# A change to a kernel

A Trainium2 kernel in Tile. Each change is traced through the code before it is run; then its result is given, and at the end why.

## The inputs

From the reference program:

~~~python
D_MODEL = 1024
BATCH = 1
SEQ = 512
DEPTH = 2
HEAD_DIM = 64
EPS = 1e-6
LRU_WIDTH = D_MODEL // 2
LRU_BLOCKS = 8
LRU_BLOCK = LRU_WIDTH // LRU_BLOCKS
LRU_CONV = 4
LRU_C = 8.0
SB_HEADS = 8
SB_WIDTH = SB_HEADS * HEAD_DIM
Q_BLOCK = 128
N_EVEN_SPLITS = 5
SWA_HEADS = D_MODEL // HEAD_DIM
SWA_KV_HEADS = 4
SWA_GROUP = SWA_HEADS // SWA_KV_HEADS
WINDOW = 128
D_FF = 2816
FFN_CONV = 3
N_EVEN = (DEPTH + 1) // 2
N_ODD = DEPTH // 2
N_MIXERS = 2
N_A = (DEPTH + 1) // 2
N_B = DEPTH // 2
N_SUB = 3
FFN_RES = 0.5
MLA_HEADS = 16
Q_LORA = 384
KV_LORA = 256
QK_NOPE = 64
QK_ROPE = 32
V_HEAD = 64
ROPE_THETA = 10000.0
DIL_GROUPS = ((128, 1), (512, 4), (2048, 16))
N_GROUPS = 3
DIL_HEADS = 16
DIL_HEAD_DIM = 64
DIL_BLOCK = 128
DIL_WIDTH = DIL_HEADS * DIL_HEAD_DIM
N_BUCKETS = 32
MAX_DISTANCE = 2048
_drawn_inputs = setup_inputs
def setup_inputs(seed=0):
    out = dict(first_inputs(seed))
    for name, value in second_inputs(seed + 1).items():
        if name != "x":
            out[name + "_2"] = value
    return out
def setup_inputs(seed=0):
    import zlib
    import numpy as np
    out = dict(_drawn_inputs(seed))
    spreads = {}
    factors = {'norm_mix_g': 8.0,
     'norm_ffn_g': 6.512,
     'ev_conv_b': 3.673,
     'ev_ba': 8.0,
     'ev_bx': 8.0,
     'ev_qn_g': 8.0,
     'ev_kn_g': 8.0,
     'od_qn_g': 8.0,
     'od_kn_g': 8.0,
     'od_sinks': 60.288,
     'ffn_conv_b': 8.0,
     'mla_q_norm_2': 64.0,
     'mla_kv_norm_2': 26.176,
     'norm_pre_2': 8.0,
     'norm_post_2': 8.0,
     'b_mod_2': 8.0,
     'ffn_w_gate_2': 3.416,
     'ffn_w_up_2': 3.176,
     'ffn_w_down_2': 3.186,
     'mla_w_in_2': 3.182,
     'mla_w_q_up_2': 3.504,
     'mla_w_kv_up_2': 3.199,
     'mla_w_o_2': 3.22,
     'dil_w_in_2': 3.238,
     'dil_w_o_2': 3.248,
     'rel_bias_2': 36.19}
    for name, (base, spread) in spreads.items():
        noise = np.random.default_rng([zlib.crc32(name.encode()), seed]).standard_normal(out[name].shape)
        drawn = base * np.exp(spread * noise) if base else spread * noise
        out[name] = __import__('jax').numpy.asarray(drawn.astype(out[name].dtype))
    for name, factor in factors.items():
        out[name] = (out[name] * factor).astype(out[name].dtype)
    return out
~~~

## The kernel

This version passes the check below. Parts that the changes do not touch are left out, as marked.

~~~python
from contextlib import ExitStack
import numpy as np
import concourse.bass as bass
import concourse.tile as tile
from concourse import mybir
F32 = mybir.dt.float32
F32R = mybir.dt.float32r
I32 = mybir.dt.int32
AF = mybir.ActivationFunctionType
ALU = mybir.AluOpType
PSUM = bass.MemoryType.PSUM
DRAM = bass.MemoryType.DRAM
SEQ, D, FF = 512, 1024, 2816
NB = D // 128
NFF = FF // 128
FF_PARTS = ((0, 6), (6, 4), (10, 6), (16, 6))
OUT_PARTS = ((0, 4), (4, 4))
EPS = 1e-6
NEG = -1e30
END_AFTER = (0, 2, 3, 5)
HALVES = (slice(0, 256), slice(256, 512))
FULL = slice(0, 512)
SLOTS = dict(h=16, y=8, o=12, v=8, t=12)
BANKS = dict(A=3, B=2, C=2, D=1)
NRAW = 3
NHL = 4
F1 = ("ffn_w_gate", "ffn_w_up", "ffn_w_down")
F2 = ("ffn_w_gate_2", "ffn_w_up_2", "ffn_w_down_2")
WIDE = [(0, 4, 0, 256), (4, 4, 0, 256)]
HEAD_G = ("ev_qn_g", "ev_kn_g", "od_qn_g", "od_kn_g")
def tok_block(t):
    return lambda z: z[:, t * 128:(t + 1) * 128]
def tok_mod4(c):
    return lambda z: z.rearrange("p (m c) -> p c m", c=4)[:, c, :]
class Net:
    def __init__(self, ctx, tc, a):
        self.tc, self.nc, self.a = tc, tc.nc, a
        pool = lambda name, **k: ctx.enter_context(tc.tile_pool(name=name, bufs=1, **k))
        self.const, self.S, self.W, self.small = pool("const"), pool("s"), pool("w"), pool("small")
        self.psp = pool("psp", space=PSUM)
        self.dram = pool("dram", space=DRAM)
        self.queue, self.work = [], []
        self.n_dma = self.n_work = self.n_used = self.n_ring = 0
        self.raw, self.parts = {}, {}
        self.mod, self.gs, self.pg = {}, {}, {}
        self.flip = 0
        self.last_silu = None
    def s(self, tag, name, dt=F32):
        return self.S.tile([128, 512], dt, tag=tag, name=name, bufs=SLOTS[tag])
    def s1(self, name, bufs, n=256):
        return self.S.tile([128, n], F32, tag=name, name=name, bufs=bufs)
    def tiny(self, tag, n, bufs=2, dt=F32):
        return self.small.tile([128, n], dt, tag=tag, name=tag, bufs=bufs)
    def ps(self, tag):
        return self.psp.tile([128, 512], F32, tag=tag, name="ps" + tag, bufs=BANKS[tag])
    def act(self, out, in_, func=AF.Copy, **k):
        return self.nc.scalar.activation(out=out, in_=in_, func=func, **k)
    def stt(self, out, in0, scalar, in1, op0=ALU.mult, op1=ALU.mult):
        self.nc.vector.scalar_tensor_tensor(out=out, in0=in0, scalar=scalar, in1=in1, op0=op0, op1=op1)
    def tt(self, out, in0, in1, op=ALU.mult, eng=None):
        (eng or self.nc.vector).tensor_tensor(out=out, in0=in0, in1=in1, op=op)
    def ts(self, out, in0, s1, s2=None, op0=ALU.mult, op1=None):
        k = {} if op1 is None else dict(op1=op1)
        self.nc.vector.tensor_scalar(out=out, in0=in0, scalar1=s1, scalar2=s2, op0=op0, **k)
    def copy(self, out, in_):
        self.nc.vector.tensor_copy(out=out, in_=in_)
    def mm(self, out, lhsT, rhs, start=True, stop=True, **k):
        self.nc.tensor.matmul(out=out, lhsT=lhsT, rhs=rhs, start=start, stop=stop, **k)
    def mm3(self, out, w, a, start, stop):
        self.mm(out, w[0], a[0], start, False)
        self.mm(out, w[0], a[1], False, False)
        self.mm(out, w[1], a[0], False, stop)
    def split(self, hi, lo, src):
        self.act(hi, src)
        self.tt(lo, src, hi, ALU.subtract)
    def hsplit(self, tag, src):
        hi, lo = self.s(tag, "hi", F32R), self.s(tag, "lo", F32R)
        self.split(hi, lo, src)
        return hi, lo
    def table(self, name, after=None):
        ins = self.nc.scalar.preload_act_table_set(name)
        self.after(ins, after)
        return ins
    def after(self, ins, prev):
        if prev is not None:
            self.tc.add_manual_dep(ins.ins, prev.ins.name, mybir.DependencyInfo(
                mybir.DependencyClass.NoSync, mybir.DependencyReason.DATA), reason="order")
    def plan_w(self, name, idx, k0, kt, c0, n, split=None, parts=None, use=True):
        ap = self.a[name]
        for i in idx:
            ap = ap[i]
        ap = ap.rearrange("(j p) n -> p j n", p=128)[:, k0:k0 + kt, c0:c0 + n]
        parts = parts or [(0, kt, c, 128) for c in range(0, n, 128)]
        self.queue.append(dict(ap=ap, kt=kt, n=n, split=split, parts=parts))
        i = len(self.queue) - 1
        if use:
            self.use(*[(i, p) for p in range(len(parts))])
        return i
    def use(self, *pieces):
        self.work += pieces
    def plan_vec(self, sub, vec):
        out = []
        src = self.ada_src[sub].rearrange("(j p) n -> p j n", p=128)
        for h in range(2):
            c0 = (self.ada_col[sub] + vec) * D + h * 512
            out += [dict(ap=src[:, 4 * m:4 * m + 4, c0:c0 + 512], kt=4, n=512, ada=(sub, vec, h, m)) for m in range(2)]
        return out
    def spread(self, ada, q0, w0, head, tail):
        pieces, chunks = self.work[w0:], self.queue[q0:]
        del self.work[w0:], self.queue[q0:]
        n, done, new = max(1, len(pieces) - tail - head), 0, {}
        for k, (i, p) in enumerate(pieces):
            if i not in new:
                new[i] = len(self.queue)
                self.queue.append(chunks[i - q0])
            self.work.append((new[i], p))
            want = min(len(ada), max(0, k + 1 - head) * len(ada) // n)
            for c in ada[done:want]:
                self.queue.append(c)
                self.work.append((len(self.queue) - 1, None))
            done = want
        return new
    def _dma(self, i):
        c = self.queue[i]
        t = self.W.tile([128, 2048], F32, tag="raw", name="raw", bufs=NRAW)
        v = t[:, :c["kt"] * c["n"]].rearrange("p (k n) -> p k n", k=c["kt"])
        self.nc.sync.dma_start(out=v, in_=c["ap"])
        self.raw[i] = v
    def _piece(self, i, part):
        c = self.queue[i]
        raw = self.raw[i]
        if part is None:
            if "first" in c:
                self._first(raw, *c["first"])
            else:
                self._ada(raw, *c["ada"])
            return
        if self.in_ring(i, part):
            hi = self.W.tile([128, 1024], F32R, tag="whi", name="whi", bufs=NHL)
            lo = self.W.tile([128, 1024], F32R, tag="wlo", name="wlo", bufs=NHL)
        else:
            hi, lo = self.s("v", "whi", F32R), self.s("t", "wlo", F32R)
        if c["split"]:
            self.parts[i, part] = c["split"](raw, hi, lo, part)
            return
        k0, kt, c0, n = c["parts"][part][:4]
        h = hi[:, :kt * n].rearrange("p (k n) -> p k n", k=kt)
        l = lo[:, :kt * n].rearrange("p (k n) -> p k n", k=kt)
        r = raw[:, k0:k0 + kt, c0:c0 + n]
        self.split(h, l, r)
        self.parts[i, part] = (h, l)
    def in_ring(self, i, part):
        p = self.queue[i].get("parts")
        return part is not None and (self.queue[i]["split"] is not None or len(p[part]) == 4)
    def _ahead(self, n_hl=NHL):
        while self.n_work < len(self.work):
            i, part = self.work[self.n_work]
            ring = self.in_ring(i, part)
            if ring and self.n_ring >= self.n_used + n_hl or part is not None and n_hl == 0:
                break
            while self.n_dma < min(len(self.queue), i + NRAW):
                self._dma(self.n_dma)
                self.n_dma += 1
            self._piece(i, part)
            self.n_work += 1
            self.n_ring += ring
    def piece(self):
        key = self.order.pop(0)
        self.n_used += self.in_ring(*key)
        self._ahead()
        return self.parts.pop(key)
    def start(self):
        self.order = [w for w in self.work if w[1] is not None]
        self._ahead(0)
    def _ada(self, raw, sub, vec, h, m):
        sc = self.silu_c[0 if sub < 4 else 1]
        if m == 0:
            self.ada_acc = self.s1("ada", 1, 512)
        acc = self.ada_acc
        for k in range(4):
            col = sc[:, 4 * m + k:4 * m + k + 1]
            if m == 0 and k == 0:
                self.ts(acc, raw[:, 0, :], col)
            else:
                self.stt(acc, raw[:, k, :], col, acc, ALU.mult, ALU.add)
        if m == 0:
            return
        ps = self.ps("C")
        for g in range(4):
            self.mm(ps[32 * g:32 * g + 32, :128], self.ones[:, :32], acc[:, g * 128:(g + 1) * 128])
        row = self.small.tile([128, 128], F32, tag="adarow", name="adarow", bufs=1)
        self.copy(row, ps[:, :128])
        self.mm(ps[:, 128:256].rearrange("p (r g) -> p r g", g=4), row, self.ident.rearrange("p (g r) -> p r g", g=4))
        if sub not in self.mod:
            self.mod[sub] = self.tiny("mod", 24, bufs=3)
        md = self.mod[sub]
        o = vec * 8 + h * 4
        b0 = self.colbase["ada_b" if sub < 4 else "b_mod_2"] + self.ada_bias[sub] + o
        self.tt(md[:, o:o + 4], ps[:, 128:132], self.cols[:, b0:b0 + 4], ALU.add)
        if h == 0:
            return
        if vec == 1:
            self.scaled_gain(sub)
        if vec == 2 and sub >= 4:
            g = self.tiny("pg", 8, bufs=2)
            c0 = self.colbase["norm_post_2"] + (sub - 4) * 8
            self.stt(g, md[:, 16:24], 1.0 if (sub - 4) % 3 == 1 else 0.5, self.cols[:, c0:c0 + 8])
            self.pg[sub] = g
    def plan_first(self, sub):
        src = self.ada_src[sub].rearrange("(j p) n -> p j n", p=128)
        c0 = self.ada_col[sub] * D
        for k in range(NB):
            ap = src[:, k, c0:c0 + 2 * D].rearrange("p (g n) -> p g n", g=4)
            self.queue.append(dict(ap=ap, kt=4, n=512, first=(sub, k)))
            self.work.append((len(self.queue) - 1, None))
    def _first(self, raw, sub, k):
        sc = self.silu_c[0 if sub < 4 else 1]
        if k == 0:
            self.first_sc = self.s("y", "first_sc").rearrange("p (k m) -> p k m", k=16)
            self.copy(self.first_sc[:, :8, :], sc.unsqueeze(2).to_broadcast([128, 8, 32]))
            self.first_ps = self.ps("D")
        ps = self.first_ps
        for g in range(4):
            self.mm(ps[32 * g:32 * g + 32, :], self.first_sc[:, k, :], raw[:, g, :], k == 0, k == NB - 1)
        if k < NB - 1:
            return
        row, out = self.s("y", "first_row"), self.ps("B")
        self.copy(row, ps)
        for i in range(4):
            sl = slice(i * 128, (i + 1) * 128)
            self.mm(out[:, sl].rearrange("p (r g) -> p r g", g=4), row[:, sl],
                    self.ident.rearrange("p (g r) -> p r g", g=4))
        md = self.mod[sub] = self.tiny("mod", 24, bufs=3)
        b0 = self.colbase["ada_b" if sub < 4 else "b_mod_2"] + self.ada_bias[sub]
        by = lambda t: t.rearrange("p (g i) -> p i g", g=4)
        self.tt(by(md[:, :16]), out.rearrange("p (i c) -> p i c", i=4)[:, :, :4], by(self.cols[:, b0:b0 + 16]), ALU.add)
        self.scaled_gain(sub)
    def scaled_gain(self, sub):
        g = self.gs[sub] = self.tiny("gs", 8, bufs=2)
        self.stt(g, self.mod[sub][:, 8:16], 1.0, self.norm_g(sub), ALU.add, ALU.mult)
    def norm_g(self, sub):
        if sub < 4:
            c0 = self.colbase["norm_ffn_g" if sub % 2 else "norm_mix_g"] + sub // 2 * 8
        else:
            c0 = self.colbase["norm_pre_2"] + (sub - 4) * 8
        return self.cols[:, c0:c0 + 8]
    def col(self, name, i=0):
        c = self.colbase[name] + i
        return self.cols[:, c:c + 1]
    def cload(self, tag, name, n=512):
        t = self.s(tag, name)
        self.nc.scalar.dma_start(out=t[:, :n], in_=self.a[name])
        return t
    def setup(self):
        nc, a, cn = self.nc, self.a, self.const
        self.ident = cn.tile([128, 128], F32, name="ident")
        vecs = [("c", 8), ("c_2", 8), ("ada_b", 96), ("norm_mix_g", 16), ("norm_ffn_g", 16), ("b_mod_2", 144),
                ("norm_pre_2", 48), ("norm_post_2", 48), ("ev_conv_w", 16), ("ev_conv_b", 4), ("ev_ba", 4),
                ("ev_bx", 4), ("ev_lam", 4), ("ffn_conv_w", 132), ("ffn_conv_b", 44), ("mla_q_norm_2", 3),
                ("mla_kv_norm_2", 2)]
# ... lines 261 to 264 left out
        self.cols = cn.tile([128, n], F32, name="cols")
        stage = [self.s("t", "stage") for _ in range((n + 127) // 128)]
        for k, (name, r) in enumerate(vecs):
            t = a[name]
            if len(t.shape) == 2:
                t = t.rearrange("a b -> (a b)")
            elif len(t.shape) == 3:
                t = t.rearrange("a b c -> (a b c)")
            t = t.rearrange("(r p) -> r p", p=128)
            done = 0
            while done < r:
                i, o = divmod(self.colbase[name] + done, 128)
                m = min(r - done, 128 - o)
                (nc.gpsimd if i else nc.scalar).dma_start(out=stage[i][o:o + m, :128], in_=t[done:done + m])
                done += m
            if k == 1:
                nc.scalar.dma_start(out=self.ident, in_=a["k_ident"])
        for name in HEAD_G:
            i, o = divmod(self.colbase[name], 128)
            nc.gpsimd.dma_start(out=stage[i][o:o + 1, :128].rearrange("p (h d) -> p h d", h=2),
                                in_=a[name].unsqueeze(1).to_broadcast([1, 2, 64]))
        for name in ("blk2", "ntri", "nones", "later", "rev"):
            t = cn.tile([128, 128], F32, name=name)
            nc.gpsimd.dma_start(out=t, in_=a["k_" + name])
            setattr(self, name, t)
        self.ones = cn.tile([128, 128], F32, name="ones")
        nc.vector.memset(self.ones, 1.0)
        self.stage = stage
        self.columns(0)
        silu = cn.tile([128, 16], F32, name="silu_c")
        self.act(silu, self.cols[:, :16], AF.Silu)
        self.silu_c = [silu[:, :8], silu[:, 8:]]
        self.ada_src, self.ada_col, self.ada_bias = {}, {}, {}
        for sub in range(10):
            if sub < 4:
                self.ada_src[sub], self.ada_col[sub] = a["ada_w"][sub // 2], 3 * (sub % 2)
                self.ada_bias[sub] = sub * 24
            else:
                self.ada_src[sub], self.ada_col[sub] = a["w_mod_2"][(sub - 4) // 3], 3 * ((sub - 4) % 3)
                self.ada_bias[sub] = (sub - 4) * 24
    def columns(self, i):
        r = min(128, self.cols.shape[1] - 128 * i)
        ps = self.ps("C")
        self.nc.tensor.transpose(out=ps[:, :r], in_=self.stage[i][:r, :128], identity=self.ident[:r, :r])
        self.copy(self.cols[:, 128 * i:128 * i + r], ps[:, :r])
    def load_x(self):
        self.x = [self.const.tile([128, 512], F32, name=f"x{j}") for j in range(NB)]
        self.new_acc()
        for t in range(4):
# ... lines 314 to 316 left out
            for g in range(2):
                ps = self.ps("A")
                for i in range(4):
                    self.nc.tensor.transpose(out=ps[:, i * 128:(i + 1) * 128], in_=xin[g][:, i * 128:(i + 1) * 128],
                                             identity=self.ident)
                for i in range(4):
                    j = g * 4 + i
                    src, dst = ps[:, i * 128:(i + 1) * 128], self.x[j][:, t * 128:(t + 1) * 128]
                    if i % 2:
                        self.act(dst, src)
                    else:
                        self.copy(dst, src)
            if t % 2:
                for j in range(NB):
                    self.add_square(t // 2, self.x[j][:, HALVES[t // 2]])
    def store_x(self, half):
        for t in (2 * half, 2 * half + 1):
            for g in range(2):
                ps = self.ps("BC"[g])
                for i in range(4):
                    j = g * 4 + i
                    self.nc.tensor.transpose(out=ps[:, i * 128:(i + 1) * 128],
                                             in_=self.x[j][:, t * 128:(t + 1) * 128], identity=self.ident)
                o = self.s("t", "xout")
                if g:
                    self.act(o, ps)
                else:
                    self.copy(o, ps)
                self.nc.sync.dma_start(out=self.a["out"][0, t * 128:(t + 1) * 128, g * 512:(g + 1) * 512], in_=o)
    def new_acc(self):
        self.acc = [None, None]
    def add_square(self, half, src, bank=None):
        first = self.acc[half] is None
        if bank:
            sq = self.s1("sq", 4)
            self.act(sq, src, AF.Square)
            if first:
                self.acc[half] = self.ps(bank)
            self.sum_features(self.acc[half], sq, first)
        elif first:
            self.acc[half] = self.s1(f"acc{half}", 1)
            self.act(self.acc[half], src, AF.Square)
        else:
            sq = self.s1("sq", 4)
            self.act(sq, src, AF.Square)
            self.tt(self.acc[half], self.acc[half], sq, ALU.add)
    def sum_features(self, ps, sq, first):
        for t in range(2):
            sl = slice(t * 128, (t + 1) * 128)
            self.mm(ps[:, sl], sq[:, sl], self.ones, first and t == 0, True, skip_group_check=True)
    def rstd(self, acc, n=D):
        ps = acc
        if acc.shape[-1] == 256:
            ps = self.ps("C")
            self.sum_features(ps, acc, True)
        m, y, w = self.tiny("rm", 2), self.tiny("ry", 2), self.tiny("rw", 2)
        self.ts(m, ps[:, 0:256:128], 1.0 / n, EPS, ALU.mult, ALU.add)
        self.ts(y.bitcast(I32), m.bitcast(I32), 1, None, ALU.logical_shift_right)
        self.ts(y.bitcast(I32), y.bitcast(I32), -1, 0x5F3759DF, ALU.mult, ALU.add)
        for _ in range(3):
            self.stt(w, m, -0.5, y)
            self.tt(w, w, y)
            self.stt(y, w, 1.5, y, ALU.add, ALU.mult)
        for t in range(2):
            d = self.s1("diag", 2, 128)
            self.ts(d, self.ident, y[:, t:t + 1])
            self.mm(ps[:, 256 + t * 128:256 + (t + 1) * 128], self.ones, d, False, True, skip_group_check=True)
        return ps[:, 256:512]
    def modulate(self, sub, half, rb=None):
        if half == 0:
            self.h = ([self.s("h", f"hh{j}", F32R) for j in range(NB)], [self.s("h", f"hl{j}", F32R) for j in range(NB)])
        gs, md, sl = self.gs[sub], self.mod[sub], HALVES[half]
        rb = self.rstd(self.acc[half]) if rb is None else rb
        for j in range(NB):
            u = self.s1("u", 3)
            hh, hl = self.h[0][j][:, sl], self.h[1][j][:, sl]
            self.stt(u, self.x[j][:, sl], gs[:, j:j + 1], rb)
            self.act(hh, u, AF.Identity, bias=md[:, j:j + 1])
            self.stt(hl, u, md[:, j:j + 1], hh, ALU.add, ALU.subtract)
    def proj(self, out, w, acts, kts=range(NB), sl=FULL):
        for i, k in enumerate(kts):
            self.mm3(out[:, sl], (w[0][:, i, :], w[1][:, i, :]), (acts[0][k][:, sl], acts[1][k][:, sl]),
                     i == 0, i == len(kts) - 1)
    def proj_halves(self, outs, acts, kts=range(NB)):
        ws = [self.piece() for _ in outs]
        for sl in HALVES:
            for out, w in zip(outs, ws):
                self.proj(out, w, acts, kts, sl)
    def proj_next(self, tag, acts, kts=range(NB)):
        ps = self.ps(tag)
        self.proj(ps, self.piece(), acts, kts)
        return ps
    def value_half(self, p, ws, acts, tb, tag, ptag):
        kts = [(k0 + i, w[0][:, i, :], w[1][:, i, :]) for k0, w in ws for i in range(w[0].shape[1])]
        ps = self.ps(ptag)
        for i in range(2):
            cut = tb(2 * p + i)
            o = ps[:, i * 256:(i + 1) * 256]
            for n, (k, wh, wl) in enumerate(kts):
                h, l = cut(acts[0][k]), cut(acts[1][k])
                self.mm(o, h, wh, n == 0, False)
                self.mm(o, h, wl, False, False)
                self.mm(o, l, wh, False, n == len(kts) - 1)
        v = self.s(tag, "v")
        self.act(v, ps)
        return [v[:, :256], v[:, 256:]]
    def values_from(self, ws, acts, tb=tok_block, tag="v", ptag="A"):
        return [v for p in range(2) for v in self.value_half(p, ws, acts, tb, tag, ptag)]
    def values(self, acts, tb=tok_block, tag="v", ptag="A"):
        w0 = self.piece()
        w1 = self.piece()
        return self.values_from([(0, w0), (4, w1)], acts, tb, tag, ptag)
    def pair_and_values(self, acts):
        outs = [self.ps("A"), self.ps("A")]
        w = [self.piece() for _ in range(4)]
        v = []
        for p, sl in enumerate(HALVES):
            for i in range(2):
                self.proj(outs[i], w[i], acts, sl=sl)
            v += self.value_half(p, [(0, w[2]), (4, w[3])], acts, tok_block, "v", "B")
        return outs, v
    def plan_out(self, name, idx, k0, kt, last):
        if not last:
            for c in range(4):
                self.plan_w(name, idx, k0, kt, c * 256, 256)
            return
        if kt > 4:
            for c in range(4):
                self.plan_w(name, idx, k0, 4, c * 256, 256, parts=[(0, 4, i * 128, 128, True) for i in range(2)])
            k0, kt = k0 + 4, kt - 4
        n = 1024 // kt
        for c in range(0, D, n):
            self.plan_w(name, idx, k0, kt, c, n, parts=[(0, kt, 0, n)])
    def last_pieces(self, kt):
        out = [[] for _ in range(NB)]
        k0 = 0
        if kt > 4:
            for j in range(NB):
                out[j].append((0, self.piece()))
            k0 = 4
        m = 8 // (kt - k0)
        for q in range(NB // m):
            w = self.piece()
            for i in range(m):
                out[q * m + i].append((k0, (w[0][:, :, i * 128:(i + 1) * 128], w[1][:, :, i * 128:(i + 1) * 128])))
        return out
    def out_part(self, sub, acts, kts, mode, perm=None, nxt=None):
        if mode != "last":
            for j in range(NB):
                ps = self.proj_next("A", acts, kts)
# ... lines 467 to 485 left out
    def finish_block(self, sub, j, ps, sl, mode):
# ... lines 487 to 497 left out
        if mode == "last":
            self.add_square(sl.start // 256, y, None)
    def end_half(self, sub, half, nxt):
        sl = HALVES[half]
        if sub >= 4:
# ... lines 503 to 520 left out
        self.modulate(nxt, half, rb)
    def mixer_out(self, sub, o, nxt, ytag="o", order=lambda t: t):
        if sub >= 4:
            self.y = [self.s(ytag, f"y{j}") for j in range(NB)]
        acts = ([], [])
        for k in range(NB):
            tag = "h" if k < 4 else "v"
            hi, lo = self.s(tag, "hi", F32R), self.s(tag, "lo", F32R)
            self.split(order(hi), order(lo), o[k])
            acts[0].append(hi)
            acts[1].append(lo)
        self.out_part(sub, acts, range(0, 4), "first")
        self.out_part(sub, acts, range(4, 8), "last", nxt=nxt)
    def plan_ffn(self, names, idx):
        for k0, kt in FF_PARTS:
            for c in range(k0, k0 + kt, 2):
                g = self.plan_w(names[0], idx, 0, NB, c * 128, 256, use=False)
                u = self.plan_w(names[1], idx, 0, NB, c * 128, 256, use=False)
                self.use((g, 0), (u, 0), (g, 1), (u, 1))
            self.plan_out(names[2], idx, k0, kt, k0 + kt == NFF)
    def ffn(self, sub, nxt, conv=None):
        if sub >= 4:
            self.y = [self.s("y", f"y{j}") for j in range(NB)]
        for k0, kt in FF_PARTS:
# ... lines 545 to 567 left out
    def rsqrt_tile(self, ss, n):
        m, y, w = self.s("t", "rsm"), self.s("t", "rsy"), self.s("t", "rsw")
        self.ts(m, ss, 1.0 / n, EPS, ALU.mult, ALU.add)
        self.act(y, m, AF.Ln)
        self.act(y, y, AF.Exp, scale=-0.5)
        self.stt(w, m, -0.5, y)
        self.tt(w, w, y)
        self.stt(y, w, 1.5, y, ALU.add, ALU.mult)
        return y
    def head_rstd(self, ps):
        sq = self.s("t", "hsq")
        self.act(sq, ps, AF.Square)
        ss = self.ps("C")
        self.mm(ss, self.blk2, sq)
        return self.rsqrt_tile(ss, 64)
    def kz_tiles(self, tag):
        out = []
        for e in range(2):
            t = self.s(tag, "kz")
            self.nc.gpsimd.memset(t[64 * (1 - e):64 * (1 - e) + 64, :], 0.0)
            out.append(t)
        return out
    def transpose4(self, blocks, perm=None, tag="t"):
        ps, t, n = self.ps("C"), self.s(tag, "pt"), 128 * len(blocks)
        for i, b in enumerate(blocks):
            self.nc.tensor.transpose(out=ps[:, i * 128:(i + 1) * 128], in_=b,
                                     identity=self.ident if perm is None else perm)
        self.flip ^= 1
        if self.flip:
            self.act(t[:, :n], ps[:, :n])
        else:
            self.copy(t[:, :n], ps[:, :n])
        return t
    def add_max(self, out, ps, bias, m):
        self.nc.vector.tensor_tensor_reduce(out=out, in0=ps, in1=bias, scale=1.0, scalar=-3e38, op0=ALU.add,
                                            op1=ALU.max, accum_out=m)
    def plan_even(self):
        w = lambda c, **k: self.plan_w("ev_w_in", (0,), 0, NB, c, 256, **k)
        for c in (0, 256, 512, 768):
            w(c)
        for c in range(2):
            w(2048 + 256 * c, parts=WIDE)
            q, k = w(1024 + 256 * c, use=False), w(1536 + 256 * c, use=False)
            self.use((q, 0), (k, 0), (q, 1), (k, 1))
        for k0, kt in OUT_PARTS:
            self.plan_out("ev_w_out", (0,), k0, kt, k0 > 0)
    def lru_rate(self):
        lam = self.cols[:, self.colbase["ev_lam"]:self.colbase["ev_lam"] + 4]
        e, t, s2, p = (self.tiny(f"lr{i}", 4, 1) for i in range(4))
        self.act(e, lam, AF.Abs)
        self.act(e, e, AF.Exp, scale=-1.0)
        self.ts(t, e, 2.0, None, ALU.add)
        self.nc.vector.reciprocal(out=t, in_=t)
        self.tt(t, t, e)
        self.tt(s2, t, t)
        self.nc.vector.memset(p, 1.0 / 19)
        for k in (17, 15, 13, 11, 9, 7, 5, 3, 1):
            self.tt(p, p, s2)
            self.ts(p, p, 1.0 / k, None, ALU.add)
        self.tt(p, p, t)
        self.ts(e, lam, -1.0, 0.0, ALU.mult, ALU.max)
        self.stt(p, p, 2.0, e, ALU.mult, ALU.add)
        self.ts(p, p, -8.0)
        return p
    def even(self, sub, nxt):
# ... lines 633 to 646 left out
        for b in range(4):
            ps = outs[b]
            cw = lambda t: self.col("ev_conv_w", t * 4 + b)
            x = self.s("o", "xc")
            self.act(x, ps, AF.Identity, scale=cw(3), bias=self.col("ev_conv_b", b))
            for sh in (1, 2, 3):
                self.stt(x[:, sh:], ps[:, :512 - sh], cw(3 - sh), x[:, sh:], ALU.mult, ALU.add)
            xc.append(x)
        for b in range(4):
            ps = self.proj_next("A", self.h)
            g = self.s("o", "gelu")
            self.act(g, ps, AF.Gelu_apprx_tanh)
            gl.append(g)
        gates = []
        for b in range(4):
            for e, bias in ((0, "ev_ba"), (1, "ev_bx")):
                ps = self.ps("B")
                self.mm(ps, bd[e][:, b, :], xc[b])
                t = self.s("t", "gate")
                last = self.act(t, ps, AF.Sigmoid, bias=self.col(bias, b))
                gates.append(t)
        th, ra = [], []
        for b in range(4):
            t = self.s("t", "th")
            last = self.act(t, gates[2 * b], AF.Tanh, scale=cl[:, b:b + 1])
            th.append(t)
        last = self.table("natural_log_exp_and_others", last)
        for b in range(4):
            t = self.s("o", "a")
            last = self.act(t, gates[2 * b], AF.Exp, scale=cl[:, b:b + 1])
            ra.append(t)
        sq = self.table("sqrt_and_others", last)
        o = [None] * 8
        for b in range(4):
            m, r, i = gates[2 * b], th[b], gates[2 * b + 1]
            self.tt(m, ra[b], ra[b])
            self.stt(r, m, 1.0, r, ALU.add, ALU.mult)
            self.ts(r, r, -1.0, 1e-34, ALU.mult, ALU.max)
            self.tt(i, i, xc[b])
            last = self.act(r, r, AF.Sqrt)
            self.after(last, sq)
            self.tt(i, i, r)
            h = self.s("y", "hr")
            nc.vector.tensor_tensor_scan(out=h, data0=ra[b], data1=i, initial=0.0, op0=ALU.mult, op1=ALU.add)
            self.tt(h, h, gl[b])
            o[b] = h
        g8 = self.tiny("g8", 1, 1)
        self.ts(g8, self.col("ev_qn_g"), 0.125)
        self.table("natural_log_exp_and_others", last)
        v = [None, None]
        v[0] = self.values(self.h)
        def q_keys():
            ps = self.proj_next("C", self.h)
            q = self.s("o", "q")
            self.stt(q, ps, g8, self.head_rstd(ps))
            return q
        def k_keys():
            ps = self.proj_next("C", self.h)
            y = self.head_rstd(ps)
            ks = self.kz_tiles("o")
            for e in range(2):
                sl = slice(64 * e, 64 * e + 64)
                self.stt(ks[e][sl], ps[sl], self.col("ev_kn_g")[sl], y[sl])
            return ks
        cur = (q_keys(), k_keys())
        for p in range(4):
# ... lines 713 to 717 left out
            o[4 + p] = self.stick_out(p, z, v[p // 2])
        self.mixer_out(sub, o, nxt)
    def stick_logits(self, q, kz):
        za0, zb0, za1, zb1, zc = (self.ps(t) for t in "AABBA")
# ... lines 722 to 724 left out
        for e in range(2):
            for kb in (0, 1, 3, 2):
                i, c0, n = where[e][kb]
                self.mm(banks[i][:, c0:c0 + n], kz[e][:, kb * 128:(kb + 1) * 128], q[:, kb * 128:],
                        start=(kb in (0, 1)) or (kb == 2 and e == 0), skip_group_check=True)
        one = (lambda u: u[:, :128]), [[1, 128]]
        ends = (lambda u: u.rearrange("p (b c) -> p b c", c=128)[:, 0:4:3, :]), [[0, 2], [1, 128]]
# ... lines 732 to 775 left out
        by = lambda t: t.rearrange("p (n e) -> p n e", e=2)
# ... lines 777 to 809 left out
    def window_out(self, st, v, v0, perm=None):
        po = self.ps("D")
        for n in range(4):
            parts = (0, 1) if n else (1,)
            bl = [(e, pr) for pr in parts for e in range(2)]
            pt = self.transpose4([st[n][:, e * 256 + pr * 128:e * 256 + pr * 128 + 128] for e, pr in bl], perm)
            for i, (e, pr) in enumerate(bl):
                self.mm(po[64 * e:64 * e + 64, n * 128:(n + 1) * 128], v[n - 1 + pr][:, v0[e]:v0[e] + 64],
                        pt[:, i * 128:(i + 1) * 128], start=pr == parts[0], stop=pr == 1)
        return po
    def plan_odd(self):
        for c in (1024, 1280, 0, 256, 512, 768):
            self.plan_w("od_w_in", (0,), 0, NB, c, 256, parts=WIDE if c == 1280 else None)
        for k0, kt in OUT_PARTS:
            self.plan_out("od_w_out", (0,), k0, kt, k0 > 0)
    def odd(self, sub, nxt):
        nc, a = self.nc, self.a
        mask = self.cload("v", "k_band", 256)
        sk = self.tiny("sinks", 16, 1)
        nc.scalar.dma_start(out=sk, in_=bass.AP(a["od_sinks"].tensor, 0, [[0, 128], [1, 16]]))
        g8 = self.tiny("g8", 1, 1)
# ... lines 831 to 834 left out
        for ps in outs:
# ... lines 836 to 846 left out
        def query():
            ps = self.proj_next("A", self.h)
            q = self.s("o", "q")
            self.stt(q, ps, g8, self.head_rstd(ps))
            return q
# ... lines 852 to 864 left out
    def plan_mla(self):
        for c, n in ((0, 256), (256, 256), (512, 160)):
            self.plan_w("mla_w_in_2", (0,), 0, NB, c, n, parts=[(0, 8, 0, 128), (0, 8, n - 128, 128)])
        for qd in range(4):
            kv = self.plan_w("mla_w_kv_up_2", (0,), 0, 2, qd * 512, 512, split=self.split_kv_up, parts=[0, 1])
            q = self.plan_w("mla_w_q_up_2", (0,), 0, 3, qd * 384, 384, split=self.split_q_up, parts=[0, 1], use=False)
            self.use((q, 0), (q, 1))
        for k0, kt in OUT_PARTS:
            self.plan_out("mla_w_o_2", (0,), k0, kt, k0 > 0)
    def split_q_up(self, raw, hi, lo, part):
        rv = raw.rearrange("p k (h c) -> p k h c", h=4)
        hv = hi[:, :768].rearrange("p (k n) -> p k n", k=3)
        lv = lo[:, :768].rearrange("p (k n) -> p k n", k=3)
        for e, moves in ((0, ((0, 0, 96), (80, 96, 16), (64, 112, 16))),
                         (1, ((64, 0, 32), (80, 32, 16), (64, 48, 16), (0, 64, 64)))):
            for src, dst, n in moves:
                c = 128 * e + dst
                self.split(hv[:, :, c:c + n], lv[:, :, c:c + n], rv[:, :, 2 * part + e, src:src + n])
        return hv, lv
    def split_kv_up(self, raw, hi, lo, part):
        hv, lv = hi[:, :512], lo[:, :512]
        v4 = lambda t: t.rearrange("p (k h c) -> p k h c", k=2, h=4)
        self.split(v4(hv), v4(lv), raw.rearrange("p k (h t c) -> p k t h c", h=4, t=2)[:, :, part])
        return hv.rearrange("p (k n) -> p k n", k=2), lv.rearrange("p (k n) -> p k n", k=2)
    def latent_norm(self, lat, gain, n):
        acc = [None, None]
# ... lines 891 to 906 left out
        return out
    def mla(self, sub, nxt):
        tabs = [self.cload("v", "k_cse"), self.cload("v", "k_cso")]
        mask = self.cload("o", "k_causal")
# ... lines 911 to 945 left out
        def queries():
            w = self.piece()
            out = []
            for e in range(2):
                ps = self.ps("A")
                self.proj(ps, cut(w, 128 * e), cq, range(3))
                t = self.s("h", "q")
                self.tt(t, ps, tabs[e])
                out.append(t)
            return out
# ... lines 956 to 996 left out
    def causal_transposed(self, st):
        blk = lambda n, kb: st[n][:, kb * 128:(kb + 1) * 128]
        ta = self.transpose4([blk(n, 0) for n in range(4)], tag="h")
        tb = self.transpose4([blk(1, 1), blk(2, 1), blk(3, 1), blk(3, 3)], tag="h")
        tc = self.transpose4([blk(2, 2), blk(3, 2)], tag="h")
        return {0: (ta, 0), 1: (tb, 0), 3: (tb, 384), 2: (tc, 0)}
# ... lines 1003 to 1016 left out
        for k0, kt in OUT_PARTS:
            self.plan_out("dil_w_o_2", (0,), k0, kt, k0 > 0)
    def dil_bias(self):
# ... lines 1020 to 1024 left out
        self.bias_dram = self.dram.tile([48, 1024], F32, name="biasvec")
        for i in range(2):
            oh = self.cload("t", f"k_oh{i}")
            ps = self.ps("C")
# ... lines 1029 to 1032 left out
    def bias_tile(self, g, h, out):
        ap = self.bias_dram
        off = (16 * g + h) * 1024 + (0, 384, 640)[g]
        self.nc.scalar.dma_start(out=out, in_=bass.AP(ap.tensor, ap.offset + off, [[1, 128], [1, out.shape[-1]]]))
    def dil_query(self, ps, g, tag):
        t = self.s(tag, "q")
        src = ps.rearrange("p (m c) -> p c m", c=4) if g else ps.rearrange("p (n i) -> p n i", i=128)
        self.act(t.rearrange("p (n i) -> p n i", i=128)[:, :, ::-1], src, scale=0.125)
        return t
    def dil_keys(self, ps, g, tag):
        ks = self.kz_tiles(tag)
        for e in range(2):
            sl = slice(64 * e, 64 * e + 64)
            dst, src = ks[e][sl], ps[sl]
            if g:
                dst, src = dst.rearrange("p (c m) -> p c m", c=4), src.rearrange("p (m c) -> p c m", c=4)
            if e:
                self.act(dst, src)
            else:
                self.copy(dst, src)
        return ks
    def dilated(self, sub, nxt):
        st0 = self.tiny("st0", 128, 1)
        st0v = st0.rearrange("p (n t h) -> p n t h", n=4, t=2)
        v, qk, bias = {}, {}, {}
        def load0(j):
            bias[j] = self.s("v", "bias0")
            for e in range(2):
                self.bias_tile(0, 2 * j + e, bias[j][:, e * 256:(e + 1) * 256])
        def project0(j):
            if j == 0:
                outs, v[0] = self.pair_and_values(self.h)
                self.dil_bias()
                load0(0)
            else:
                outs = [self.proj_next("A", self.h), self.proj_next("A", self.h)]
            if j + 1 < NB:
                load0(j + 1)
            qk[j] = self.dil_query(outs[0], 0, "o"), self.dil_keys(outs[1], 0, "o")
            if j % 2 == 0 and j:
                v[j // 2] = self.values(self.h)
# ... lines 1074 to 1089 left out
        def project12(j):
            if j % 2 == 0:
                v[j // 2] = [self.values(self.h, tok_mod4) for _ in range(2)]
            out = []
            for g in (1, 2):
                q = self.dil_query(self.proj_next("A", self.h), g, "o")
                out.append((q, self.dil_keys(self.proj_next("A", self.h), g, "o")))
            qk[j] = out
        project12(0)
        ps = self.ps("C")
# ... lines 1100 to 1119 left out
        def by_residue(t):
            return t.rearrange("p (m c) -> p c m", c=4)
        self.mixer_out(sub, [t.rearrange("p (c m) -> p c m", c=4) for t in u0], nxt, order=by_residue)
    def dil_scores(self, j, qk, s0):
# ... lines 1124 to 1127 left out
        sc = {}
# ... lines 1129 to 1145 left out
        mx, den, t, w0 = (self.tiny(n, 8, 2) for n in ("dmx", "dden", "dt", "dw0"))
# ... lines 1147 to 1149 left out
        for g in range(2):
            self.tt(m[g], m[g], mx, ALU.subtract)
        for z in (w0, m[0], m[1]):
            self.act(z, z, AF.Exp)
        self.tt(v3(den), v3(w0), s0[:, 1])
        for g in range(2):
            self.tt(t, m[g], sm[g])
            self.tt(den, den, t, ALU.add)
        nc.vector.reciprocal(out=den, in_=den)
        for z in (w0, m[0], m[1]):
            self.tt(z, z, den)
        for (g, e), s in sc.items():
            s3 = s.rearrange("p (c k) -> p c k", c=4)
            self.tt(s3, s3, m[g][:, 4 * e:4 * e + 4].unsqueeze(2).to_broadcast([128, 4, 128]))
        lw = self.s("t", "lw")
        self.copy(lw.rearrange("p (c e d) -> p c e d", c=4, e=2),
                  w0.rearrange("p (e c) -> p c e", e=2).unsqueeze(3).to_broadcast([128, 4, 2, 64]))
        return sc, lw
    def dil_out(self, j, w, v, u0):
        sc, lw = w
        pw = self.ps("C")
        for c in range(4):
            self.mm(pw[:, c * 128:(c + 1) * 128], lw[:, c * 128:(c + 1) * 128], self.rev)
        self.tt(u0, pw, u0)
        po = self.ps("D")
        pts = {k: self.transpose4([s[:, c * 128:(c + 1) * 128] for c in range(4)], self.rev) for k, s in sc.items()}
        i = j % 2
        for c in range(4):
            for g in range(2):
                for e in range(2):
                    vo = i * 128 + e * 64
                    self.mm(po[64 * e:64 * e + 64, c * 128:(c + 1) * 128], v[g][c][:, vo:vo + 64],
                            pts[g, e][:, c * 128:(c + 1) * 128], start=g == 0, stop=g == 1)
        self.tt(u0, po, u0, ALU.add)
def body(tc, a, subs=range(10)):
    subs = list(subs)
    with ExitStack() as ctx:
        n = Net(ctx, tc, a)
        n.setup()
        if subs[0]:
            for i in range(1, len(n.stage)):
                n.columns(i)
        plan(n, subs)
        n.load_x()
        rb = [n.rstd(acc) for acc in n.acc]
        n.start()
        n.modulate(subs[0], 0, rb[0])
        n._ahead()
        n.modulate(subs[0], 1, rb[1])
        if not subs[0]:
            for i in range(1, len(n.stage)):
                n.columns(i)
        for i, sub in enumerate(subs):
            run(n, sub, subs[i + 1] if i + 1 < len(subs) else None)
def plan(n, subs):
    n.plan_first(subs[0])
    extra = n.plan_vec(subs[0], 2)
    if subs[0]:
        for c in extra:
            n.queue.append(c)
            n.work.append((len(n.queue) - 1, None))
        extra = []
    for i, sub in enumerate(subs):
        q0, w0 = len(n.queue), len(n.work)
        if sub == 0:
            n.plan_even()
        elif sub == 2:
            n.plan_odd()
        elif sub == 5:
            n.plan_mla()
        elif sub == 8:
            n.plan_dil()
        elif sub < 4:
            n.plan_ffn(F1, (sub // 2,))
        else:
            n.plan_ffn(F2, ((sub - 4) // 3, 0 if (sub - 4) % 3 == 0 else 1))
        if i + 1 < len(subs):
            extra = extra + [c for v in (0, 1, 2) for c in n.plan_vec(subs[i + 1], v)]
        n.spread(extra, q0, w0, 6, 10)
        extra = []
def run(n, sub, nxt):
    if sub == 0:
        n.even(sub, nxt)
    elif sub == 2:
        n.odd(sub, nxt)
    elif sub == 5:
        n.mla(sub, nxt)
    elif sub == 8:
        n.dilated(sub, nxt)
    else:
        n.ffn(sub, nxt, conv=sub // 2 if sub < 4 else None)
def buckets(dist):
    f = np.float32
    d = np.maximum(dist, 1).astype(f)
    large = 16 + (np.log(d / f(16)) / f(np.log(2048 / 16)) * f(16)).astype(np.int32)
    return np.where(dist < 16, dist, np.minimum(large, 31))
def constants():
    k = {}
    f = np.float32
    k["k_ident"] = np.eye(128, dtype=f)
# ... lines 1250 to 1252 left out
    k["k_ntri"] = -(r[:, None] >= r[None]).astype(f)
    k["k_nones"] = -np.ones((128, 128), f)
    k["k_later"] = np.where(r[None] > r[:, None], 0, NEG).astype(f)
    j = np.arange(256)
# ... lines 1257 to 1267 left out
    k["k_c4"] = np.tile(c2, (4, 1)).astype(f)
    k["k_s4"] = np.tile(s2, (4, 1)).astype(f)
# ... lines 1270 to 1277 left out
    for base, rel, ok, dil in ((0, 255 - i, (255 - i >= 0) & (255 - i <= 128), 1),
                               (384, 127 - i[:255], 127 - i[:255] >= 0, 4),
                               (640, 127 - i[:255], (127 - i[:255] >= 0) & ((127 - i[:255]) % 4 == 0), 4)):
        b = buckets(np.maximum(rel, 0) * dil)
        for n in range(len(rel)):
            if ok[n]:
                oh[32, base + n] = 0.0
# ... lines 1285 to 1287 left out
def kernel(**inputs):
# ... lines 1289 to 1292 left out
    for name, value in {**inputs, **constants()}.items():
        v = np.ascontiguousarray(value)
        arrays[f"in_{name}_dram"] = v
        aps[name] = nc.dram_tensor(f"in_{name}_dram", v.shape, mybir.dt.from_np(v.dtype), kind="ExternalInput").ap()
    aps["out"] = nc.dram_tensor("out_0_dram", (1, SEQ, D), F32, kind="ExternalOutput").ap()
# ... lines 1298 to 1302 left out
~~~

## The check

Each version is built for the chip and then run in the instruction-level simulator with its race detector on. The run must end, and the outputs must be finite and agree with the reference within bounds. A version can fail by a data race, a semaphore race, a deadlock, NaN or inf, wrong values, a read of memory that it has not written, or a refusal by the build. The simulator fills memory that was never written with NaN and refuses most reads of bytes that still belong to an earlier tile. Tile gives a tile its slot at its first write; tiles of one tag take their slots in the order in which the code first writes them, while other ready work may be reordered; a deadlock over slots is found when the kernel is built.

## Change 1, to the kernel above

~~~diff
--- before.py
+++ after.py
@@ -98,12 +98,12 @@
         return i
     def use(self, *pieces):
         self.work += pieces
-    def plan_vec(self, sub, vec):
+    def plan_vec(self, sub, vec, pe=False):
         out = []
         src = self.ada_src[sub].rearrange("(j p) n -> p j n", p=128)
         for h in range(2):
             c0 = (self.ada_col[sub] + vec) * D + h * 512
-            out += [dict(ap=src[:, 4 * m:4 * m + 4, c0:c0 + 512], kt=4, n=512, ada=(sub, vec, h, m)) for m in range(2)]
+            out += [dict(ap=src[:, 4 * m:4 * m + 4, c0:c0 + 512], kt=4, n=512, ada=(sub, vec, h, m, pe)) for m in range(2)]
         return out
     def spread(self, ada, q0, w0, head, tail):
         pieces, chunks = self.work[w0:], self.queue[q0:]
@@ -172,37 +172,49 @@
     def start(self):
         self.order = [w for w in self.work if w[1] is not None]
         self._ahead(0)
-    def _ada(self, raw, sub, vec, h, m):
+    def _ada(self, raw, sub, vec, h, m, pe):
         sc = self.silu_c[0 if sub < 4 else 1]
         if m == 0:
-            self.ada_acc = self.s1("ada", 1, 512)
+            self.ada_acc = self.ps("C") if pe else self.s1("ada", 1, 512)
         acc = self.ada_acc
         for k in range(4):
-            col = sc[:, 4 * m + k:4 * m + k + 1]
-            if m == 0 and k == 0:
-                self.ts(acc, raw[:, 0, :], col)
+            i = 4 * m + k
+            if pe:
+                self.mm(acc[32 * k:32 * k + 32, :], self.first_sc[:, i, :], raw[:, k, :], m == 0, m == 1)
+            elif i == 0:
+                self.ts(acc, raw[:, 0, :], sc[:, :1])
             else:
-                self.stt(acc, raw[:, k, :], col, acc, ALU.mult, ALU.add)
+                self.stt(acc, raw[:, k, :], sc[:, i:i + 1], acc, ALU.mult, ALU.add)
         if m == 0:
             return
-        ps = self.ps("C")
-        for g in range(4):
-            self.mm(ps[32 * g:32 * g + 32, :128], self.ones[:, :32], acc[:, g * 128:(g + 1) * 128])
-        row = self.small.tile([128, 128], F32, tag="adarow", name="adarow", bufs=1)
-        self.copy(row, ps[:, :128])
-        self.mm(ps[:, 128:256].rearrange("p (r g) -> p r g", g=4), row, self.ident.rearrange("p (g r) -> p r g", g=4))
+        if pe:
+            row, ps = self.s("t", "adarow"), self.ps("C")
+            self.act(row, acc)
+            for i in range(4):
+                sl = slice(i * 128, (i + 1) * 128)
+                self.mm(ps[:, sl], row[:, sl], self.quarters)
+            col = ps[:, ::128]
+        else:
+            ps = self.ps("C")
+            for g in range(4):
+                self.mm(ps[32 * g:32 * g + 32, :128], self.ones[:, :32], acc[:, g * 128:(g + 1) * 128])
+            row = self.small.tile([128, 128], F32, tag="adarow", name="adarow", bufs=1)
+            self.copy(row, ps[:, :128])
+            self.mm(ps[:, 128:256].rearrange("p (r g) -> p r g", g=4), row,
+                    self.ident.rearrange("p (g r) -> p r g", g=4))
+            col = ps[:, 128:132]
         if sub not in self.mod:
-            self.mod[sub] = self.tiny("mod", 24, bufs=3)
+            self.mod[sub] = self.tiny("mod", 24, bufs=4)
         md = self.mod[sub]
         o = vec * 8 + h * 4
         b0 = self.colbase["ada_b" if sub < 4 else "b_mod_2"] + self.ada_bias[sub] + o
-        self.tt(md[:, o:o + 4], ps[:, 128:132], self.cols[:, b0:b0 + 4], ALU.add)
+        self.tt(md[:, o:o + 4], col, self.cols[:, b0:b0 + 4], ALU.add)
         if h == 0:
             return
         if vec == 1:
             self.scaled_gain(sub)
         if vec == 2 and sub >= 4:
-            g = self.tiny("pg", 8, bufs=2)
+            g = self.tiny("pg", 8, bufs=3)
             c0 = self.colbase["norm_post_2"] + (sub - 4) * 8
             self.stt(g, md[:, 16:24], 1.0 if (sub - 4) % 3 == 1 else 0.5, self.cols[:, c0:c0 + 8])
             self.pg[sub] = g
@@ -230,13 +242,13 @@
             sl = slice(i * 128, (i + 1) * 128)
             self.mm(out[:, sl].rearrange("p (r g) -> p r g", g=4), row[:, sl],
                     self.ident.rearrange("p (g r) -> p r g", g=4))
-        md = self.mod[sub] = self.tiny("mod", 24, bufs=3)
+        md = self.mod[sub] = self.tiny("mod", 24, bufs=4)
         b0 = self.colbase["ada_b" if sub < 4 else "b_mod_2"] + self.ada_bias[sub]
         by = lambda t: t.rearrange("p (g i) -> p i g", g=4)
         self.tt(by(md[:, :16]), out.rearrange("p (i c) -> p i c", i=4)[:, :, :4], by(self.cols[:, b0:b0 + 16]), ALU.add)
         self.scaled_gain(sub)
     def scaled_gain(self, sub):
-        g = self.gs[sub] = self.tiny("gs", 8, bufs=2)
+        g = self.gs[sub] = self.tiny("gs", 8, bufs=3)
         self.stt(g, self.mod[sub][:, 8:16], 1.0, self.norm_g(sub), ALU.add, ALU.mult)
     def norm_g(self, sub):
         if sub < 4:
@@ -288,6 +300,10 @@
             nc.gpsimd.dma_start(out=t, in_=a["k_" + name])
             setattr(self, name, t)
         self.ones = cn.tile([128, 128], F32, name="ones")
+        self.quarters = self.s("y", "quarters")[:, :128]
+        nc.vector.memset(self.quarters, 0.0)
+        for g in range(4):
+            nc.vector.memset(self.quarters[32 * g:32 * g + 1, :], 1.0)
         nc.vector.memset(self.ones, 1.0)
         self.stage = stage
         self.columns(0)
@@ -670,10 +686,11 @@
             t = self.s("t", "th")
             last = self.act(t, gates[2 * b], AF.Tanh, scale=cl[:, b:b + 1])
             th.append(t)
-        last = self.table("natural_log_exp_and_others", last)
+        le = self.table("natural_log_exp_and_others", last)
         for b in range(4):
             t = self.s("o", "a")
             last = self.act(t, gates[2 * b], AF.Exp, scale=cl[:, b:b + 1])
+            self.after(last, le)
             ra.append(t)
         sq = self.table("sqrt_and_others", last)
         o = [None] * 8
@@ -1203,12 +1220,14 @@
             run(n, sub, subs[i + 1] if i + 1 < len(subs) else None)
 def plan(n, subs):
     n.plan_first(subs[0])
-    extra = n.plan_vec(subs[0], 2)
-    if subs[0]:
+    pe = subs[0] == 0
+    extra = n.plan_vec(subs[0], 2, pe)
+    if not pe:
         for c in extra:
             n.queue.append(c)
             n.work.append((len(n.queue) - 1, None))
         extra = []
+    done = {subs[0]}
     for i, sub in enumerate(subs):
         q0, w0 = len(n.queue), len(n.work)
         if sub == 0:
@@ -1223,9 +1242,11 @@
             n.plan_ffn(F1, (sub // 2,))
         else:
             n.plan_ffn(F2, ((sub - 4) // 3, 0 if (sub - 4) % 3 == 0 else 1))
-        if i + 1 < len(subs):
-            extra = extra + [c for v in (0, 1, 2) for c in n.plan_vec(subs[i + 1], v)]
-        n.spread(extra, q0, w0, 6, 10)
+        for nxt in subs[i + 1:i + (3 if sub not in (0, 2, 5) else 2)]:
+            if nxt not in done and (nxt == subs[i + 1] or subs[i + 1] in (2, 5)):
+                extra = extra + [c for v in (0, 1, 2) for c in n.plan_vec(nxt, v, sub == 0)]
+                done.add(nxt)
+        n.spread(extra, q0, w0, 0 if sub == 0 else 6, 10)
         extra = []
 def run(n, sub, nxt):
     if sub == 0:
~~~

### Trace

1. The hunks, in order.
- `plan_vec` gains `pe`, carried as a fifth field of the `ada` tuple.
- `_ada` gains `pe`. The pe accumulator is PSUM tag C (2 banks), written in four 32-partition groups. Its row is a tile of SBUF tag t, followed by a second C tile and `self.quarters`. The non-pe arm keeps its old operations. `mod` goes to 4 buffers and `pg` to 3.
- `_first` and `scaled_gain`: `mod` 4, `gs` 3.
- `setup`: `quarters` takes a slot of SBUF tag y and gets five memsets.
- `even`: the table load is named `le`, and each Exp is ordered after it.
- `plan`: pe adas for sub 0, a `done` set, lookahead of two subs after an ffn, and head 0 instead of 6 for sub 0.

2. Is the pe arithmetic right? `first_sc[:, i, :]` is [128, 32], the silu column i repeated 32 times. For m = 0, i is 0..3; for m = 1, i is 4..7. Group k, partitions 32k..32k+31, accumulates chunks k and 4+k. `row` copies all 128 partitions. `quarters` is 1.0 on partitions 0, 32, 64, 96 and 0 elsewhere, so `row[:, sl].T @ quarters` sums one partition per group, giving the full feature sum in every column. `ps[:, ::128]` picks columns 0, 128, 256, 384, one per i, hence [128, 4]. This matches `md[:, o:o + 4]`.

3. Do the start flags clear one another? The four m = 0 matmuls write one bank in four different quadrants. The Trainium skill's PSUM page puts the clear at bank × written quadrant, so each `first_mm` clears only its own group. In the second C tile, four starts at disjoint columns clear bits only; no later matmul accumulates there. Closed by that zero region.

4. Who writes the new reads? `first_sc` is written at `_first` k = 0, and `start()` runs every first item through `_ahead(0)` before any piece. Only `[:, :8, :]` is written, and i reaches 7. The pe adas are those planned for sub 0 with targets 0 and 1, both using `silu_c[0]`. The memsets of `quarters` stand in `setup`, with starts 0, 32, 64, 96. The bias columns for `ada_b` are 16..111, inside `columns(0)`.

5. Tag y has 8 slots. `quarters`, `first_sc`, and later four `hr` tiles make six live at once. The load_x lines are left out, so any y use there is not counted.

6. The table edge in `even`: `le` follows the last Tanh, each Exp follows `le`, and `sq` follows the last Exp. No backward edge appears, so this part closes.

7. A pe accumulator now holds a C bank from its m = 0 item to its m = 1 item. Where do these items fall? Pieces of `plan_even`: four 256-wide projections give 8. Two rounds of WIDE (2) plus q, k, q, k (4) give 12. The first output part gives 4 × 2 = 8, and the last part, with n = 1024 // 4 = 256, gives 4. The total is 32.
Adas: 4 for sub 0 vector 2, plus 12 for sub 1 (`subs[1:2]`), which is 16. In `spread`, n = 32 - 10 - 0 = 22, so the count after piece p (from 1) is 16p // 22.
First: p=1 gives 0, p=2 gives 1, p=3 gives 2. Middle: p=13 gives 9, p=14 gives 10, p=15 gives 10, p=16 gives 11, p=17 gives 12. End: p=21 gives 15, p=22 gives 16. An odd count means an m = 0 whose m = 1 has not been issued.

8. What has been traced by the code at use u? `piece` raises `n_used` to u, and `_ahead` goes on until `self.n_ring >= self.n_used + n_hl`, with n_hl = 4. All even pieces are ring pieces: each part tuple has length 4. Items with part None never break the loop, so the adas behind piece u + 4 are also issued. At use u the ada count is 16(u+4) // 22.

9. Which uses are which? Four for the conv inputs (`outs`, whose lines are left out, but the work order fixes them as pieces 1..4), 5..8 for gelu, 9 and 10 for `v[0] = self.values(self.h)`, 11 for `q_keys`, 12 for `k_keys`.
At u = 11 the count is 240 // 22 = 10, so nothing is open. At u = 12 it is 256 // 22 = 11. Item 11 has index 10, an m = 0 (sub 1, vector 1, h 1). Its accumulator is open through the rest of `k_keys`.

10. Follow the C banks in `k_keys`. `ps = self.proj_next("C", self.h)` calls `self.ps("C")` and then `self.piece()`. Inside piece, the ada matmuls make the first write of the accumulator: bank one. Then `self.proj` writes `ps`: bank two. `head_rstd` then runs `ss = self.ps("C")` and `self.mm(ss, self.blk2, sq)`, needing a third tile with `BANKS` C = 2.
Can `ps` be released? Its last readers are the copies into `ks`, which take `y[sl]` from `rsqrt_tile(ss, 64)`, and so need `ss`. It cannot.

11. Can the accumulator be released instead, by work pulled forward? Its m = 1 matmuls come at u = 13, later in the code. They write an already placed tile and could be reordered. Its last reader, though, is `self.act(row, acc)`, where `row` is `self.s("t", "adarow")`. Tag t tiles are first written in code order. `rsqrt_tile` in `k_keys` writes `rsm`, `rsy` and `rsw` of tag t earlier in the code than this row, and `rsm` reads `ss`. So row waits for `rsm`, `rsm` for `ss`, `ss` for a C bank, and the accumulator's bank waits for row. The cycle closes on every schedule.

12. Did the earlier form have it? Its accumulator between m = 0 and m = 1 was `s1("ada", 1, 512)` in SBUF, and its C tile opened and closed inside one m = 1 call. The held bank is new.

13. Are earlier open windows also fatal? Odd counts occur at u = 1, 3, 4, 6 and 9. In the printed lines, the convolution and gelu use tag A, and the gates use B. `columns(i)` runs at count 2, closed. None of these needs two more C banks, so `k_keys` at piece 12 is the first block seen.

14. The remaining places: ffn lookahead adds earlier `mod`, `gs` and `pg` tiles. For sub 1 the targets are 2 and 3, so `mod` for 1, 2, 3 are live, within 4, and `gs` within 3. Those adas are non-pe. The ffn body is partly left out and is not guessed at.

15. Weighing: the values, flags and initial writes are sound. The C bank held across work items meets `head_rstd` in the first `k_keys`, which needs two C banks of its own. The t-tag order prevents relief. This is a cycle over slots, independent of timing and met when the kernel is built, so a deadlock is forecast.

Verdict before the run: it deadlocks (chance of passing: 5 in 100).

### Result

The version deadlocked.

~~~text
DeadlockException: Deadlock detected!
Tile g8_5729 (needed by I-5730, InstTensorScalarPtr from kernel.py::64) is waiting for a slot of tag 'g8' (without tag= or offset=, a tile's tag is its name) of pool 'small' (bufs=1); all of that tag's slots are held by g8_1072.
Tile hi_2115 (needed by I-2117, InstActivation from kernel.py::57) is waiting for a slot of tag 'h' of pool 's' (bufs=16); all of that tag's slots are held by hh0_382, hh1_383, hh2_384, hh3_385, hh4_386, hh5_387, hh6_388, hh7_389, hl0_390, hl1_391, hl2_392, hl3_393, hl4_394, hl5_395, hl6_396, hl7_397.
Tile whi_1353 (needed by I-1355, InstActivation from kernel.py::57) is waiting for a slot of tag 'whi' (without tag= or offset=, a tile's tag is its name) of pool 'w' (bufs=4); all of that tag's slots are held by whi_1075, whi_1086, whi_1209, whi_1253.
Tile psC_1290 (needed by I-1291, InstMatmult from kernel.py::68) is waiting for a slot of tag 'C' of pool 'psp' (bufs=2); all of that tag's slots are held by psC_1252, psC_1259.
Tile raw_1413 (needed by I-1414, InstDMACopy from kernel.py::127) is waiting for a slot of tag 'raw' (without tag= or offset=, a tile's tag is its name) of pool 'w' (bufs=3); all of that tag's slots are held by raw_1207, raw_1351, raw_1357.
If the tiles on a line above must be live at the same time, raise bufs= for their tag or give some of them another tag.
  line 1319, in kernel: with tile.TileContext(nc) as tc:
~~~

## Trying a fix

Steps 7 to 11 found it. In the fourth message line psC_1252 is the projection in `k_keys`, psC_1259 the half-built accumulator, and psC_1290 is `ss`. The m = 0 and m = 1 items must stay adjacent in the work list, so no bank outlives one `_ahead` call.

~~~diff
--- before.py
+++ after.py
@@ -116,4 +116,5 @@
             self.work.append((new[i], p))
             want = min(len(ada), max(0, k + 1 - head) * len(ada) // n)
+            want -= want % 2
             for c in ada[done:want]:
                 self.queue.append(c)
~~~

Every `ada` list has even length, and `_ahead` never breaks before a None item, so each pair runs inside one call. The accumulator's last read precedes the second C tile's first write. Each m = 1 item keeps its place and only m = 0 moves later, so the last pair still follows piece 22. The risk is tag y: `quarters` and `first_sc` hold 2 of 8 slots, and left-out attention outputs likely use y too. Chance of passing: 80 in 100.

The patched version passed the check.

The run confirms that the paired order builds and passes the check, the y slots included; it was not run on a chip. The patch cures the fault and keeps the change's pe path. "must stay adjacent" is too strong: closing the bank otherwise would also do. The rounding also delays m = 0 items of lists that are not pe and needed no cure, so their spreading is coarser. The y risk rested on left-out lines.

## Why change 1 failed

The deciding rule comes from the code, the stated Tile rule and the message: a slot is given at a tile's first write, and `BANKS` gives tag C two. Before the change the sum open between the two items lay in SBUF tag `ada`, and its C tile opened and closed within one m = 1 call. The tag t link is likely rather than shown: it rests on first writes following code order, and the message prints no t line.

On a chip. The build stops while the instructions are being ordered, so no program exists and nothing reaches a chip.

The trace in hindsight. The forecast was right. Step 10 decided it, and steps 7 to 9 put it at the right place, use 12.

Step 13 says "In the printed lines, the convolution and gelu use tag A". Only gelu is printed so: the allocation of `outs` is left out. The deadlock lies later, so the earlier windows did not stop the build. Step 1 says "lookahead of two subs after an ffn". That is too broad: the second sub is planned only where `subs[i + 1] in (2, 5)`, so only after subs 1 and 4. The deadlock does not turn on it. The recounts of 32 pieces, n = 22 and the odd counts at 1, 3, 4, 6 and 9 hold.

The patched version issues both items of a pair after the same piece and passes, which agrees with the open window as the fault. Step 5 left any y use in left-out lines uncounted; the pass shows that the tag's 8 slots suffice in that version.

To carry over. When an accumulator moves from SBUF into a PSUM tag and stays open between interleaved work items, find every block the open window spans and count the tiles of that tag live there. Check also whether the copy that closes the window has to wait, through its own tag, for a tile that needs the held slot.
